# Front phase of the hybrid block: batched gate and forget logits, early half of the pool projection, new homes for PSUM and staging tiles

A Trainium2 kernel in Tile, reviewed for correctness before it was run.

## The reference

~~~python
import jax, jax.numpy as jnp
from jax import lax
import numpy as np
D_MODEL = 1024
BATCH = 1
SEQ = 1024
DEPTH = 1
CHUNK = 64
Q_BLOCK = 128
EPS = 1e-6
POOL_WIDTH = D_MODEL // 4
POOL_WINDOWS = (2, 4, 8, 16)
POOL_GROUPS = len(POOL_WINDOWS)
POOL_GROUP = POOL_WIDTH // POOL_GROUPS
GLA_WIDTH = D_MODEL // 4
GLA_HEADS = 4
GLA_HEAD_DIM = GLA_WIDTH // GLA_HEADS
GLA_GATE_RANK = 16
GLA_TAU = 16.0
FOX_WIDTH = D_MODEL - POOL_WIDTH - GLA_WIDTH
FOX_HEAD_DIM = 64
FOX_HEADS = FOX_WIDTH // FOX_HEAD_DIM
D_FF = ((-(-8 * D_MODEL // 3)) + 255) // 256 * 256
IN_SIZES = (POOL_WIDTH,
            GLA_WIDTH, GLA_WIDTH, GLA_WIDTH, GLA_WIDTH,
            GLA_GATE_RANK,
            FOX_WIDTH, FOX_WIDTH, FOX_WIDTH,
            FOX_HEADS)
IN_WIDTH = sum(IN_SIZES)
kernel_name = "hybrid_pool_gla_fox_block"
def _split_points():
    pts, acc = [], 0
    for s in IN_SIZES[:-1]:
        acc += s
        pts.append(acc)
    return pts
def rmsnorm(x, g):
    x32 = x.astype(jnp.float32)
    y = x32 * lax.rsqrt(jnp.mean(x32 * x32, axis=-1, keepdims=True) + EPS) * g.astype(jnp.float32)
    return y.astype(x.dtype)
def pool_mixer(u, w_pool, pool_scale):
    B, T, _ = u.shape
    u32 = u.astype(jnp.float32)
    cs = jnp.cumsum(u32, axis=1)
    cs_pad = jnp.concatenate([jnp.zeros((B, 1, POOL_WIDTH), jnp.float32), cs], axis=1)
    t1 = jnp.arange(1, T + 1)
    means = []
    for gi, w in enumerate(POOL_WINDOWS):
        lo, hi = gi * POOL_GROUP, (gi + 1) * POOL_GROUP
        lagged = jnp.concatenate([jnp.zeros((B, w - 1, POOL_GROUP), jnp.float32),
                                  cs_pad[:, :T - w + 1, lo:hi]], axis=1)
        cnt = jnp.minimum(t1, w).astype(jnp.float32)
        means.append((cs[:, :, lo:hi] - lagged) / cnt[None, :, None])
    d = (jnp.concatenate(means, axis=-1) - u32).astype(u.dtype)
    d = d.reshape(B, T, POOL_GROUPS, POOL_GROUP)
    y = jnp.einsum('btgc,gcd->btgd', d, w_pool).reshape(B, T, POOL_WIDTH)
    return y * pool_scale
def gla_mixer(q, k, v, g, a_low, w_a_up, b_a, gla_gn):
    B, T, _ = q.shape
    H, Dh, C = GLA_HEADS, GLA_HEAD_DIM, CHUNK
    NC = T // C
    def heads(z):
        return z.astype(jnp.float32).reshape(B, NC, C, H, Dh).transpose(0, 3, 1, 2, 4)
    log_a = jax.nn.log_sigmoid(jnp.einsum('btr,rd->btd', a_low.astype(jnp.float32),
                                          w_a_up.astype(jnp.float32)) + b_a.astype(jnp.float32)) / GLA_TAU
    qh = heads(q) * (Dh ** -0.5)
    kh, vh, la = heads(k), heads(v), heads(log_a)
    bcum = jnp.cumsum(la, axis=3)
    b_last = bcum[:, :, :, -1:, :]
    ref = bcum[:, :, :, C // 2 - 1:C // 2, :]
    q_in = qh * jnp.exp(bcum - ref)
    k_in = kh * jnp.exp(ref - bcum)
    causal = jnp.tril(jnp.ones((C, C), dtype=bool))
    att = jnp.where(causal, jnp.einsum('bhncd,bhnsd->bhncs', q_in, k_in), 0.0)
    o_intra = jnp.einsum('bhncs,bhnse->bhnce', att, vh)
    kv = jnp.einsum('bhncd,bhnce->bhnde', kh * jnp.exp(b_last - bcum), vh)
    dec = jnp.exp(b_last[:, :, :, 0, :])
    def step(S, inp):
        kv_n, dec_n = inp
        return dec_n[..., None] * S + kv_n, S
    S0 = jnp.zeros((B, H, Dh, Dh), jnp.float32)
    _, S_prev = lax.scan(step, S0, (kv.transpose(2, 0, 1, 3, 4), dec.transpose(2, 0, 1, 3)))
    S_prev = S_prev.transpose(1, 2, 0, 3, 4)
    o_inter = jnp.einsum('bhncd,bhnde->bhnce', qh * jnp.exp(bcum), S_prev)
    o = o_intra + o_inter
    o = o * lax.rsqrt(jnp.mean(o * o, axis=-1, keepdims=True) + EPS)
    o = o.transpose(0, 2, 3, 1, 4).reshape(B, T, GLA_WIDTH) * gla_gn.astype(jnp.float32)
    return (o * jax.nn.silu(g.astype(jnp.float32))).astype(q.dtype)
def fox_mixer(q, k, v, f_logit, b_f):
    B, T, _ = q.shape
    H, Dh = FOX_HEADS, FOX_HEAD_DIM
    nb = T // Q_BLOCK
    def heads(z):
        return z.astype(jnp.float32).reshape(B, T, H, Dh).transpose(0, 2, 1, 3)
    qh = heads(q) * (Dh ** -0.5)
    kh, vh = heads(k), heads(v)
    logf = jax.nn.log_sigmoid(f_logit.astype(jnp.float32) + b_f.astype(jnp.float32))
    F = jnp.cumsum(logf, axis=1).transpose(0, 2, 1)
    q_blocks = qh.reshape(B, H, nb, Q_BLOCK, Dh).transpose(2, 0, 1, 3, 4)
    F_blocks = F.reshape(B, H, nb, Q_BLOCK).transpose(2, 0, 1, 3)
    kpos = jnp.arange(T)
    def block(args):
        qb, Fb, i = args
        s = jnp.einsum('bhqd,bhkd->bhqk', qb, kh) + Fb[..., None] - F[:, :, None, :]
        qpos = i * Q_BLOCK + jnp.arange(Q_BLOCK)
        s = jnp.where(kpos[None, :] <= qpos[:, None], s, -jnp.inf)
        p = jax.nn.softmax(s, axis=-1)
        return jnp.einsum('bhqk,bhkd->bhqd', p, vh)
    o = lax.map(block, (q_blocks, F_blocks, jnp.arange(nb)))
    return o.transpose(1, 0, 3, 2, 4).reshape(B, T, FOX_WIDTH).astype(q.dtype)
def setup_inputs(seed: int = 0) -> dict:
    key = jax.random.key(seed)
    ks = jax.random.split(key, 16)
    f32 = jnp.float32
    nrm = lambda k, shape: jax.random.normal(k, shape, f32)
    return {
        "x": nrm(ks[0], (BATCH, SEQ, D_MODEL)),
        "ln1": 1.0 + 0.02 * nrm(ks[1], (DEPTH, D_MODEL)),
        "w_in": nrm(ks[2], (DEPTH, D_MODEL, IN_WIDTH)) * D_MODEL ** -0.5,
        "w_pool": nrm(ks[3], (DEPTH, POOL_GROUPS, POOL_GROUP, POOL_GROUP)) * POOL_GROUP ** -0.5,
        "pool_scale": 0.5 + 0.1 * nrm(ks[4], (DEPTH, POOL_WIDTH)),
        "w_a_up": nrm(ks[5], (DEPTH, GLA_GATE_RANK, GLA_WIDTH)) * GLA_GATE_RANK ** -0.5,
        "b_a": 0.1 * nrm(ks[6], (DEPTH, GLA_WIDTH)),
        "gla_gn": 1.0 + 0.02 * nrm(ks[7], (DEPTH, GLA_WIDTH)),
        "b_f": 3.0 + 0.5 * nrm(ks[8], (DEPTH, FOX_HEADS)),
        "w_o": nrm(ks[9], (DEPTH, D_MODEL, D_MODEL)) * D_MODEL ** -0.5,
        "ln2": 1.0 + 0.02 * nrm(ks[10], (DEPTH, D_MODEL)),
        "w_gu": nrm(ks[11], (DEPTH, D_MODEL, 2 * D_FF)) * D_MODEL ** -0.5,
        "w_down": nrm(ks[12], (DEPTH, D_FF, D_MODEL)) * D_FF ** -0.5,
        "ln_f": 1.0 + 0.02 * nrm(ks[13], (D_MODEL,)),
    }
def reference(x, ln1, w_in, w_pool, pool_scale, w_a_up, b_a, gla_gn, b_f, w_o, ln2, w_gu, w_down, ln_f):
    pts = _split_points()
    for l in range(DEPTH):
        h = rmsnorm(x, ln1[l])
        z = jnp.einsum('btd,de->bte', h, w_in[l])
        u_pool, gq, gk, gv, gg, ga, fq, fk, fv, ff = jnp.split(z, pts, axis=-1)
        y_pool = pool_mixer(u_pool, w_pool[l], pool_scale[l])
        y_gla = gla_mixer(gq, gk, gv, gg, ga, w_a_up[l], b_a[l], gla_gn[l])
        y_fox = fox_mixer(fq, fk, fv, ff, b_f[l])
        mix = jnp.concatenate([y_pool.astype(x.dtype), y_gla.astype(x.dtype), y_fox.astype(x.dtype)], axis=-1)
        x = x + jnp.einsum('btd,de->bte', mix, w_o[l])
        h = rmsnorm(x, ln2[l])
        gate, up = jnp.split(jnp.einsum('btd,df->btf', h, w_gu[l]), 2, axis=-1)
        x = x + jnp.einsum('btf,fd->btd', jax.nn.silu(gate) * up, w_down[l])
    return rmsnorm(x, ln_f)
_drawn_inputs = setup_inputs
def setup_inputs(seed=0):
    import zlib
    import numpy as np
    out = dict(_drawn_inputs(seed))
    spreads = {}
    factors = {'ln1': 3.421, 'b_a': 3.95, 'gla_gn': 8.0, 'ln2': 4.235, 'ln_f': 7.515, 'pool_scale': 2.876}
    for name, (base, spread) in spreads.items():
        noise = np.random.default_rng([zlib.crc32(name.encode()), seed]).standard_normal(out[name].shape)
        drawn = base * np.exp(spread * noise) if base else spread * noise
        out[name] = __import__('jax').numpy.asarray(drawn.astype(out[name].dtype))
    for name, factor in factors.items():
        out[name] = (out[name] * factor).astype(out[name].dtype)
    return out
~~~

## The kernel before

This version passed the check below.

Parts that the change does not touch are left out, as marked.

~~~python
from contextlib import ExitStack
import numpy as np
import concourse.bass as bass
import concourse.tile as tile
from concourse import mybir
from concourse._compat import with_exitstack
F32 = mybir.dt.float32
F32R = mybir.dt.float32r
BF16 = mybir.dt.bfloat16
I8 = mybir.dt.int8
AF = mybir.ActivationFunctionType
ALU = mybir.AluOpType
AX = mybir.AxisListType
T = 1024
D = 1024
P = 128
NT = T // P
NK = D // P
NF = 22
EPS = 1e-6
NSLOT = 33
AHEAD = 3
LAST = 3
BANKS = {"s": 3, "pt": 2, "o": 1, "gm": 2}
RINGS = {"p": 6, "pp": 3, "fb": 2, "wr": 2, "w": 4}
@with_exitstack
def tile_hybrid_block(ctx: ExitStack, tc, x, w_fv, w_gv, w_zt, w_o, w_gu, w_down, ln, w_pool, w_a3, chans, b_f, consts, out):
    nc = tc.nc
    ACT, DVE, POOL, PE, SP = nc.scalar, nc.vector, nc.gpsimd, nc.tensor, nc.sync
    big = ctx.enter_context(tc.tile_pool(name="big", bufs=1))
    cst = ctx.enter_context(tc.tile_pool(name="cst", bufs=1))
    sml = ctx.enter_context(tc.tile_pool(name="sml", bufs=12))
    dpool = ctx.enter_context(tc.tile_pool(name="dp", bufs=1, space=bass.MemoryType.DRAM))
    rng = ctx.enter_context(tc.tile_pool(name="rng", bufs=1))
    idle = list(range(NSLOT))
    where = {}
    rings, n_ = {}, NSLOT
    for tag_, len_ in RINGS.items():
        rings[tag_] = list(range(n_, n_ + len_))
        n_ += len_
    def G(name, dtype=F32):
        i = idle.pop(0)
        t_ = big.tile([P, 1024], dtype, tag=f"g{i}", name=name)
        where[name] = i
        return t_
    def free(*names):
        for n in names:
            idle.append(where.pop(n))
    def R(name, dtype=F32, tag="p"):
        i = rings[tag].pop(0)
        rings[tag].append(i)
        return big.tile([P, 1024], dtype, tag=f"g{i}", name=name)
    def S(name, cols=1, dtype=F32):
        return sml.tile([P, cols], dtype, tag=f"s{cols}", name=name)
    def f(ap):
        return ap.bitcast(F32)
    ident = cst.tile([P, P], F32, name="ident")
    misc = G("misc")
    cc, wpb, a3 = misc[:, 0:290], misc[:, 290:546].rearrange("p (j e) -> p j e", j=2), misc[0:48, 546:802]
    rc16, invw = cc[:, 256:288], cc[:, 288:290]
    ch = cst.tile([P, 6], F32, name="ch")
    bfc = cst.tile([8, 1], F32, name="bfc")
    identb = cst.tile([P, P], BF16, name="identb")
    maskb = cst.tile([P, P], BF16, name="maskb")
    gmask = cst.tile([P, P], I8, name="gmask")
    mhalf = cst.tile([P, 16], F32, name="mhalf")
    wa = G("wa", F32R)[0:48, 0:256]
    Ft = cst.tile([P, 64], F32, name="Ft")
    POOL.memset(mhalf, -0.5)
    ACT.preload_act_table_set("natural_log_exp_and_others")
    def rstd_of(ss, n, name):
        w = ss.shape[1]
        v = S(f"{name}_v", w)
        DVE.tensor_scalar(out=v, in0=ss, scalar1=1.0 / n, scalar2=EPS, op0=ALU.mult, op1=ALU.add)
        r = S(f"{name}_r", w)
        POOL.tensor_tensor(out=r, in0=v, in1=mhalf[:, 0:w], op=ALU.pow)
        return r
    def rstd_D(ms, parts, name):
        v, r = S(f"{name}_v"), S(f"{name}_r")
        extra = ms[:, 1:2] if parts == 2 else 0.0
        DVE.tensor_scalar(out=v, in0=ms[:, 0:1], scalar1=extra, scalar2=EPS, op0=ALU.add, op1=ALU.add)
        POOL.tensor_tensor(out=r, in0=v, in1=mhalf[:, 0:1], op=ALU.pow)
        return r
    pst = ctx.enter_context(tc.tile_pool(name="pst", bufs=1, space=bass.MemoryType.PSUM))
    def PS(tag, name):
        return pst.tile([P, 512], F32, tag=tag, name=name, bufs=BANKS[tag])
    def split_w(src, raw, hi, lo, n, eng):
        SP.dma_start(raw[:, 0:n], src)
        ACT.activation(hi[:, 0:n], raw[:, 0:n], AF.Copy)
        eng.tensor_tensor(out=lo[:, 0:n], in0=raw[:, 0:n], in1=f(hi[:, 0:n]), op=ALU.subtract)
        return hi, lo
    def load_w(src, name, n=1024, eng=None):
        raw, (hi, lo) = R(f"{name}r", tag="wr"), (R(f"{name}{h}", F32R, tag="w") for h in "hl")
        return split_w(src, raw, hi, lo, n, eng or DVE)
    def load_g(src, name, n=1024, eng=None, tag="wr"):
        if tag in rings:
            raw, own = R(f"{name}r", tag=tag), False
        else:
            raw, own = G(f"{name}r"), True
        r = split_w(src, raw, G(f"{name}h", F32R), G(f"{name}l", F32R), n, eng or DVE)
        if own:
            free(f"{name}r")
        return r
    def half(name, dtype=F32):
        return rng.tile([P, 512], dtype, tag="tmp", name=name, bufs=2)
    def gemm(ps, terms):
        n, last = 0, 3 * len(terms) - 1
        for (ah, al), (bh, bl) in terms:
            for a, b in ((ah, bh), (ah, bl), (al, bh)):
                PE.matmul(ps, a, b, start=(n == 0), stop=(n == last))
                n += 1
    def new_T(name):
        return [[[G(f"{name}{k}_{c}_{h}", F32R).rearrange("p (k t) -> p k t", k=2) for h in range(2)] for c in range(2)]
                for k in range(4)]
    def names_T(name):
        return [f"{name}{k}_{c}_{h}" for k in range(4) for c in range(2) for h in range(2)]
    def norm_T(src, gain, hT, tb, name, sq, pts, parts=1):
        ss = S(f"{name}ss{tb}", 2)
        cols = [slice(i * D // parts, (i + 1) * D // parts) for i in range(parts)]
        for i, c in enumerate(cols):
            ACT.activation(sq[:, c], src[:, c], AF.Square, scale=D ** -0.5, accum_out=ss[:, i:i + 1])
        r = rstd_D(ss, parts, f"{name}{tb}")
        for c in cols:
            DVE.scalar_tensor_tensor(out=sq[:, c], in0=src[:, c], scalar=r[:, 0:1], in1=gain[:, c], op0=ALU.mult, op1=ALU.mult)
        c, o = tb // 4, slice((tb % 4) * P, (tb % 4) * P + P)
        for half in range(2):
            pt = pts[half]
            for j in range(4):
                k = 4 * half + j
                PE.transpose(pt[:, j * P:(j + 1) * P], sq[:, k * P:(k + 1) * P], ident)
            for j in range(2):
                hi, lo = hT[2 * half + j][c]
                pv = pt[:, 2 * j * P:(2 * j + 2) * P].rearrange("p (k t) -> p k t", k=2)
                ACT.activation(hi[:, :, o], pv, AF.Copy)
                DVE.tensor_tensor(out=lo[:, :, o], in0=pv, in1=f(hi[:, :, o]), op=ALU.subtract)
    def tok(hT, k, tb):
        o = slice((tb % 4) * P, (tb % 4) * P + P)
        return tuple(t_[:, k % 2, o] for t_ in hT[k // 2][tb // 4])
    def chunk(hT, k, c):
        return tuple(t_[:, k % 2, :] for t_ in hT[k // 2][c])
    hT = new_T("hT")
    ln1 = G("ln1b")
    POOL.dma_start(ln1, ln[0:1, :].broadcast_to([P, D]))
    xt = [R(f"x{tb}", tag="p" if tb < 6 else "pp") for tb in range(NT)]
    for c in range(2):
        SP.dma_start(xt[0][:, c * 512:c * 512 + 512], x[0:P, c * 512:c * 512 + 512])
    SP.dma_start(ident, consts[:, 0:128])
    gvw = []
    def load_gv():
        for i in range(3):
            n = 280 * (3 if i < 2 else 2)
            gvw.append(load_g(w_gv[:, 840 * i:840 * i + n], f"wgv{i}", n, tag="wr" if i < 2 else "pp"))
            if i == 0:
                SP.dma_start(xt[1], x[P:2 * P, :])
        for tb in range(2, NT):
            SP.dma_start(xt[tb], x[tb * P:(tb + 1) * P, :])
        SP.dma_start(bfc, b_f)
    gv = [G(f"gv{i}") for i in range(2)]
    fx = G("fx")
    aT = G("aT", F32R)
    for tb in range(NT):
        norm_T(xt[tb], ln1, hT, tb, "n1", R(f"n1sq{tb}", tag="fb"), [PS("s", f"n1s{tb}"), PS("pt", f"n1t{tb}")],
               2 if tb == 0 else 1)
        if tb == 0:
            load_gv()
        ps = PS("gm", f"psg{tb}")
        gemm(ps[:, 0:280], [(tok(hT, k, tb), tuple(w_[:, (k % 3) * 280:(k % 3) * 280 + 280] for w_ in gvw[k // 3]))
                            for k in range(NK)])
        tsl = slice(tb * P, (tb + 1) * P)
        ACT.activation(gv[tb // 4][:, (tb % 4) * 256:(tb % 4 + 1) * 256], ps[:, 0:256], AF.Copy)
        g3 = half(f"g3_{tb}", F32R)[:, 0:56]
        ACT.activation(g3[:, 0:16], ps[:, 264:280], AF.Copy)
        DVE.tensor_tensor(out=g3[:, 16:32], in0=ps[:, 264:280], in1=f(g3[:, 0:16]), op=ALU.subtract)
        DVE.tensor_copy(g3[:, 32:48], f(g3[:, 0:16]))
        g4 = f(g3[:, 48:56])
        DVE.tensor_copy(g4, ps[:, 256:264])
        pa = PS("o", f"pa{tb}")
        PE.transpose(pa[0:48, 0:P], f(g3[:, 0:48]), ident)
        PE.transpose(pa[0:8, P:2 * P], g4, ident)
        ACT.activation(aT[0:48, tsl], pa[0:48, 0:P], AF.Copy)
        DVE.tensor_scalar(out=fx[0:8, tsl], in0=pa[0:8, P:2 * P], scalar1=bfc[:, 0:1], scalar2=None, op0=ALU.add)
    SP.dma_start(cc, consts[:, 128:418])
    SP.dma_start(a3, w_a3)
    SP.dma_start(ch, chans)
    SP.dma_start(wpb, w_pool)
    POOL.tensor_copy(identb, ident)
    POOL.tensor_copy(maskb, cc[:, 0:128])
    POOL.tensor_copy(gmask, cc[:, 128:256])
    DVE.tensor_copy(wa, a3)
    DVE.tensor_tensor(out=wa[32:48, :], in0=a3[32:48, :], in1=f(wa[32:48, :]), op=ALU.subtract)
    free("ln1b", *[f"wgv{i}{h}" for i in range(3) for h in "hl"])
    def log_sigmoid(items):
        for xv, _, t in items:
            DVE.scalar_tensor_tensor(out=t, in0=xv, scalar=-1.0, in1=xv, op0=ALU.mult, op1=ALU.min)
            ACT.activation(t, t, AF.Exp)
        for xv, dst, t in items:
            ACT.activation(t, t, AF.Ln, bias=1.0)
            DVE.scalar_tensor_tensor(out=dst, in0=xv, scalar=0.0, in1=t, op0=ALU.min, op1=ALU.subtract)
    def project(ct, name):
        hi, lo = load_w(w_zt[:, ct, :], name, eng=POOL)
        for c in range(2):
            ps = PS("gm", f"{name}p{c}")
            gemm(ps, [((hi[:, k * P:(k + 1) * P], lo[:, k * P:(k + 1) * P]), chunk(hT, k, c)) for k in range(NK)])
            yield slice(c * 512, c * 512 + 512), ps
    mixd = dpool.tile([7, P, T], F32, name="mixd")
    last_mix = []
    Fd = dpool.tile([8, T], F32, name="Fd")
    e3 = lambda t: t.rearrange("p (n c) -> p n c", c=64)
    reset = G("reset")
    DVE.memset(reset, 1.0)
    DVE.memset(e3(reset)[:, :, 0:1], 0.0)
    decs, bcs = [], []
    def decays():
        las = []
        for j in range(2):
            la = R(f"la{j}")
            for c in range(2):
                csl = slice(c * 512, c * 512 + 512)
                ps = PS("s", f"pla{j}_{c}")
                PE.matmul(ps, wa[:, j * P:(j + 1) * P], aT[0:48, csl], start=True, stop=True)
                DVE.tensor_scalar(out=la[:, csl], in0=ps, scalar1=ch[:, 2 + j:3 + j], scalar2=None, op0=ALU.add)
            las.append(la)
        lft = R("lft")
        log_sigmoid([(la, la, R(f"lat{j}", tag="pp")) for j, la in enumerate(las)] + [(fx[0:8], fx[0:8], lft[0:8])])
        for j, la in enumerate(las):
            bc = G(f"bc{j}")
            DVE.tensor_tensor_scan(out=bc, data0=reset, data1=la, initial=0.0, op0=ALU.mult, op1=ALU.add)
            bcs.append(bc)
        ones, Fc = R("ones"), R("Fc")
        DVE.memset(ones[0:8], 1.0)
        DVE.tensor_tensor_scan(out=Fc[0:8], data0=ones[0:8], data1=fx[0:8], initial=0.0, op0=ALU.mult, op1=ALU.add)
        SP.dma_start(Fd, Fc[0:8])
        pf = PS("o", "pf")
        for tb in range(NT):
            PE.transpose(pf[:, tb * 8:(tb + 1) * 8], Fc[0:8, tb * P:(tb + 1) * P], ident[0:8, 0:8])
        DVE.tensor_copy(Ft, pf[:, 0:64])
        free("fx")
    def gla_qk(j):
        bc = bcs[j]
        b3 = e3(bc)
        dc = cst.tile([P, 16], F32, name=f"dec{j}")
        decs.append(dc)
        ACT.activation(dc, b3[:, :, 63], AF.Exp, scale=1.0 / 16)
        d1, d2, eq = G(f"d1_{j}"), R(f"d2_{j}"), G(f"eq{j}")
        POOL.tensor_tensor(out=e3(d1), in0=b3, in1=b3[:, :, 31:32].broadcast_to([P, 16, 64]), op=ALU.subtract)
        POOL.tensor_tensor(out=e3(d2), in0=b3[:, :, 63:64].broadcast_to([P, 16, 64]), in1=b3, op=ALU.subtract)
        ACT.activation(eq, d1, AF.Exp, scale=1.0 / 16)
        ACT.activation(d1, d1, AF.Exp, scale=-1.0 / 16)
        ACT.activation(d2, d2, AF.Exp, scale=1.0 / 16)
        ACT.activation(bc, bc, AF.Exp, scale=1.0 / 16)
        k_, q_ = R(f"gk{j}"), R(f"gq{j}")
        for csl, ps in project(8 + 2 * j, f"zgk{j}"):
            ACT.activation(k_[:, csl], ps, AF.Copy)
        DVE.tensor_tensor(out=d2, in0=k_, in1=d2, op=ALU.mult)
        DVE.tensor_tensor(out=d1, in0=k_, in1=d1, op=ALU.mult)
        for csl, ps in project(9 + 2 * j, f"zgq{j}"):
            ACT.activation(q_[:, csl], ps, AF.Copy, scale=0.125)
        DVE.tensor_tensor(out=eq, in0=q_, in1=eq, op=ALU.mult)
        POOL.tensor_tensor(out=bc, in0=q_, in1=bc, op=ALU.mult)
        kt = G(f"k2t{j}")
        for h in range(2):
            pt = PS("pt", f"pk{j}_{h}")
            for i in range(4):
                tb = 4 * h + i
                PE.transpose(pt[:, i * P:(i + 1) * P], d2[:, tb * P:(tb + 1) * P], ident)
            ACT.activation(kt[:, h * 512:(h + 1) * 512], pt, AF.Copy)
        return eq, d1, bc, kt
    def gla_state(j, kt):
        St = G(f"St{j}")
        POOL.memset(St[:, 0:64], 0.0)
        ps = [PS("s", f"pkv{j}_{q}") for q in range(2)]
        for n in range(15):
            tb, r = n // 2, slice(64 * (n % 2), 64 * (n % 2) + 64)
            o = ps[n % 2][:, (n // 2) * 64:(n // 2) * 64 + 64]
            for a in range(2):
                PE.matmul(o[64 * a:64 * a + 64], kt[r, tb * P + 64 * a:tb * P + 64 * a + 64],
                          gv[tb // 4][r, (tb % 4) * 256 + (2 * j + a) * 64:(tb % 4) * 256 + (2 * j + a + 1) * 64],
                          start=True, stop=True)
        for n in range(15):
            o = ps[n % 2][:, (n // 2) * 64:(n // 2) * 64 + 64]
            DVE.scalar_tensor_tensor(out=St[:, (n + 1) * 64:(n + 2) * 64], in0=St[:, n * 64:(n + 1) * 64],
                                     scalar=decs[j][:, n:n + 1], in1=o, op0=ALU.mult, op1=ALU.add)
        free(f"k2t{j}")
        return St
    attb = [G(f"attb{i}") for i in range(2)]
    for t_ in attb:
        DVE.memset(t_, 0.0)
    def gla_out(j, qi, ki, qe, St):
        sg = R(f"sg{j}")
        for csl, ps in project(12 + j, f"zgg{j}"):
            ACT.activation(sg[:, csl], ps, AF.Silu)
        y = R(f"gy{j}")
        for c in range(2):
            pat = [PS("pt", f"pat{j}_{c}_{a}") for a in range(2)]
            po = [PS("s", f"po{j}_{c}_{a}") for a in range(2)]
            ab = attb[c]
            for i in range(4):
                tb = 4 * c + i
                tsl = slice(tb * P, (tb + 1) * P)
                for a in range(2):
                    r = slice(64 * a, 64 * a + 64)
                    PE.matmul(pat[a][:, i * P:(i + 1) * P], ki[r, tsl], qi[r, tsl], start=True, stop=True)
            for a in range(2):
                DVE.copy_predicated(ab[:, a * 512:(a + 1) * 512].rearrange("p (m t) -> p m t", t=P),
                                    gmask.rearrange("p (o t) -> p o t", o=1).broadcast_to([P, 4, P]),
                                    pat[a].rearrange("p (m t) -> p m t", t=P))
            for i in range(4):
                tb = 4 * c + i
                for a in range(2):
                    r = slice(64 * a, 64 * a + 64)
                    h = 2 * j + a
                    o = po[a][:, i * 64:i * 64 + 64]
                    PE.matmul(o, ab[:, (4 * a + i) * P:(4 * a + i + 1) * P], gv[c][:, i * 256 + h * 64:i * 256 + (h + 1) * 64],
                              start=True, stop=False)
                    for q in range(2):
                        n = 2 * tb + q
                        PE.matmul(o[64 * q:64 * q + 64], qe[r, n * 64:(n + 1) * 64], St[r, n * 64:(n + 1) * 64],
                                  start=False, stop=True)
            pv = [t_[:, 0:256].rearrange("p (i e) -> p i e", e=64) for t_ in po]
            on = R(f"on{j}_{c}", tag="pp")
            o4 = on[:, 0:512].rearrange("p (i a e) -> p a i e", i=4, a=2)
            for a in range(2):
                ACT.activation(o4[:, a], pv[a], AF.Square)
            ss = S(f"gss{j}{c}", 8)
            DVE.tensor_reduce(out=ss.rearrange("p (a i) -> p a i", a=2), in_=o4, axis=AX.X, op=ALU.add)
            r4 = rstd_of(ss, 64, f"gn{j}{c}")
            r5 = r4.rearrange("p (a i o) -> p a i o", a=2, o=1)
            for a in range(2):
                DVE.tensor_tensor(out=o4[:, a], in0=pv[a], in1=r5[:, a].broadcast_to([P, 4, 64]), op=ALU.mult)
            pt = PS("o", f"pot{j}_{c}")
            csl = slice(c * 512, c * 512 + 512)
            for i in range(4):
                PE.transpose(pt[:, i * P:(i + 1) * P], on[:, i * P:(i + 1) * P], ident)
            DVE.scalar_tensor_tensor(out=y[:, csl], in0=pt, scalar=ch[:, j:j + 1], in1=sg[:, csl], op0=ALU.mult, op1=ALU.mult)
        SP.dma_start(mixd[2 + j], y)
        free(f"d1_{j}", f"eq{j}", f"bc{j}", f"St{j}")
    def pool_in(j):
        u = G(f"u{j}")
        for csl, ps in project(14 + j, f"zp{j}"):
            ACT.activation(u[:, csl], ps, AF.Copy)
        return u
    def pool_tile(j, u):
        def shifted(src, k, name, rows=slice(0, 128)):
            d = R(name)
            DVE.tensor_copy(d[rows, 0:k], src[rows, 0:k])
            DVE.tensor_tensor(out=d[rows, k:T], in0=src[rows, k:T], in1=src[rows, 0:T - k], op=ALU.add)
            return d
        up = slice(64, 128)
        s = shifted(u, 1, f"ps2_{j}")
        if j == 0:
            s2 = shifted(s, 2, "ps4_0", up)
        else:
            s = shifted(s, 2, "ps4_1")
            s = shifted(s, 4, "ps8_1")
            s2 = shifted(s, 8, "ps16_1", up)
        DVE.tensor_copy(s[up], s2[up])
        d = R(f"pd{j}")
        DVE.scalar_tensor_tensor(out=d, in0=s, scalar=invw[:, j:j + 1], in1=u, op0=ALU.mult, op1=ALU.subtract)
        DVE.tensor_tensor(out=s[:, 0:16], in0=s[:, 0:16], in1=rc16[:, 16 * j:16 * j + 16], op=ALU.mult)
        DVE.tensor_tensor(out=d[:, 0:16], in0=s[:, 0:16], in1=u[:, 0:16], op=ALU.subtract)
        y = R(f"py{j}")
        for c in range(2):
            csl = slice(c * 512, c * 512 + 512)
            ps = PS("s", f"py{j}_{c}")
            PE.matmul(ps, wpb[:, j, :], d[:, csl], start=True, stop=True)
            ACT.activation(y[:, csl], ps, AF.Copy, scale=ch[:, 4 + j:5 + j])
        SP.dma_start(mixd[j], y)
        free(f"u{j}")
    def fox_values(q):
        V = [[G(f"v{2 * q + j}_{i}", F32R).rearrange("p (t h s e) -> p t h s e", t=4, h=2, s=2) for i in range(2)] for j in range(2)]
        ws = [load_w(w_fv[:, q, i * 1024:(i + 1) * 1024], f"wfv{q}_{i}", eng=POOL) for i in range(2)]
        for tb in range(NT):
            ps = PS("gm", f"psv{q}_{tb}")
            gemm(ps[:, 0:256], [(tok(hT, k, tb), tuple(w_[:, (k % 4) * 256:(k % 4) * 256 + 256] for w_ in ws[k // 4]))
                                for k in range(NK)])
            for j in range(2):
                v_ = V[j][tb // 4][:, tb % 4]
                pv = ps[:, 128 * j:128 * j + 128].rearrange("p (h e) -> p h e", h=2)
                ACT.activation(v_[:, :, 0], pv, AF.Copy)
                DVE.tensor_tensor(out=v_[:, :, 1], in0=pv, in1=f(v_[:, :, 0]), op=ALU.subtract)
        return V
    def fox_qk(p):
        Q, K = ([G(f"{n}{p}_{a}", F32R) for a in range(2)] for n in "qk")
        kl = G(f"kl{p}", F32R)
        own = [slice(0, 64), slice(64, 128)]
        for csl, ps in project(2 * p, f"zq{p}"):
            for a in range(2):
                ACT.activation(Q[a][own[a], csl], ps[own[a]], AF.Copy, scale=0.125)
                DVE.scalar_tensor_tensor(out=Q[a][own[1 - a], csl], in0=ps[own[a]], scalar=0.125, in1=f(Q[a][own[a], csl]),
                                         op0=ALU.mult, op1=ALU.subtract)
        for csl, ps in project(2 * p + 1, f"zk{p}"):
            for a in range(2):
                ACT.activation(K[a][own[a], csl], ps[own[a]], AF.Copy)
                DVE.tensor_tensor(out=kl[own[a], csl], in0=ps[own[a]], in1=f(K[a][own[a], csl]), op=ALU.subtract)
                POOL.tensor_copy(K[a][own[1 - a], csl], f(K[a][own[a], csl]))
        return Q, K, kl
    def fox_item(p, a, m, ops, fb, V):
        Q, K, kl = ops[0][a], ops[1][a], ops[2]
        nm = f"{p}_{a}_{m}"
        rows = slice(64 * a, 64 * a + 64)
        Pb = []
        for i in range(2):
            qb = 2 * m + i
            W = P * (qb + 1)
            nh = 1 if W <= 512 else 2
            w = W // nh
            qs = slice(qb * P, (qb + 1) * P)
            mx, nb, l, rl = (S(f"{n_}{nm}_{i}") for n_ in ("mx", "nb", "l", "rl"))
            if m >= 2:
# ... lines 410 to 416 left out
            for h in range(nh):
                s = PS("s", f"s{nm}_{i}_{h}")
                ks = slice(h * w, (h + 1) * w)
                last = h == nh - 1
                PE.matmul(s[:, 0:w], Q[:, qs], K[:, ks], start=True, stop=False)
                PE.matmul(s[:, 0:w], Q[rows, qs], kl[rows, ks], start=False, stop=not last)
                if last:
                    PE.matmul(s[:, w - P:w], identb, maskb, start=False, stop=True)
                t_ = mx if last else S(f"mw{nm}_{i}")
                DVE.tensor_tensor_reduce(out=pb[:, ks], in0=s[:, 0:w], in1=fb[:, ks], scale=1.0, scalar=top,
                                         op0=ALU.subtract, op1=ALU.max, accum_out=t_)
                top = t_[:, 0:1]
            ft = Ft[:, qb * 8 + 2 * p + a:qb * 8 + 2 * p + a + 1]
            DVE.scalar_tensor_tensor(out=nb, in0=mx, scalar=ft, in1=ft, op0=ALU.add, op1=ALU.subtract, reverse1=True)
            ACT.activation(pb[:, 0:W], pb[:, 0:W], AF.Exp, bias=nb[:, 0:1], accum_out=l)
            DVE.reciprocal(rl, l)
            if i == 0:
                POOL.tensor_tensor(out=pb[:, 0:W], in0=pb[:, 0:W], in1=rl[:, 0:1].broadcast_to([P, W]), op=ALU.mult)
            else:
                DVE.tensor_scalar(out=pb[:, 0:W], in0=pb[:, 0:W], scalar1=rl[:, 0:1], scalar2=None, op0=ALU.mult)
            Pb.append(pb)
        o = PS("o", f"o{nm}")
        for n in range(m + 1):
            pt = PS("pt", f"pt{nm}_{n}")
            pp = R(f"pp{nm}_{n}", F32R, tag="pp")
            cut = P if n == m else 0
            for b in range(2):
                for i in range(b if cut else 0, 2):
                    o0 = 256 * b + P * i - cut * b
                    PE.transpose(pt[:, o0:o0 + P], Pb[i][:, (2 * n + b) * P:(2 * n + b + 1) * P], ident)
            w = 512 - cut
            ACT.activation(pp[:, 0:w], pt[:, 0:w], AF.Copy)
            DVE.tensor_tensor(out=pp[:, 512:512 + w], in0=pt[:, 0:w], in1=f(pp[:, 0:w]), op=ALU.subtract)
            for b in range(2):
                kb = 2 * n + b
# ... lines 452 to 458 left out
                for n_, args in enumerate((high, both) if last else (both, high)):
                    PE.matmul(*args, start=(kb == 0 and n_ == 0), stop=(last and n_ == 1))
        tmp = half(f"ot{nm}")
        ot, oy = tmp[0:64, 0:256], tmp[:, 256:512]
        ACT.activation(ot, o[64:128, 0:256], AF.Copy)
        DVE.tensor_tensor(out=oy[rows], in0=o[0:64, 0:256], in1=ot, op=ALU.add)
        if p < 3:
            SP.dma_start(mixd[4 + p, rows, m * 256:(m + 1) * 256], oy[rows])
        else:
            hi, lo = (last_mix[m % 2][rows, h, (m // 2) * 256:(m // 2 + 1) * 256] for h in range(2))
            ACT.activation(hi, oy[rows], AF.Copy)
            POOL.tensor_tensor(out=lo, in0=oy[rows], in1=f(hi), op=ALU.subtract)
    def fox_attend(p, ops, V):
        fbs = []
        for a in range(2):
            fb = R(f"fb{p}_{a}", tag="fb")
            SP.dma_start(fb, Fd[2 * p + a:2 * p + a + 1, :].broadcast_to([P, T]))
            fbs.append(fb)
        for a, m in ([(a, m) for a in range(2) for m in range(4)] if p < 3 else [(a, m) for m in (3, 1, 2, 0) for a in range(2)]):
            fox_item(p, a, m, ops, fbs[a], V)
    x3d = [dpool.tile([P, D], F32, name=f"x3d{tb}") for tb in range(NT)]
    def load_mix(k0, g):
        mixes = []
        for k in range(k0, k0 + 4):
            if k == 7:
                mixes.append(last_mix[g])
                free(f"mr6_{g}")
                break
            if k % 2 == 0:
                raw = G(f"mr{k}_{g}").rearrange("p (k c t) -> p k c t", k=2, c=2)
            t_ = G(f"mix{k}_{g}", F32R).rearrange("p (h t) -> p h t", h=2)
            src = raw[:, k % 2]
            SP.dma_start(src, mixd[k].rearrange("p (c g t) -> p c g t", c=2, g=2)[:, :, g])
            hi, lo = (t_[:, h].rearrange("p (c t) -> p c t", c=2) for h in range(2))
            ACT.activation(hi, src, AF.Copy)
            POOL.tensor_tensor(out=lo, in0=src, in1=f(hi), op=ALU.subtract)
            mixes.append(t_)
            if k % 2:
                free(f"mr{k - 1}_{g}")
        return mixes
    def out_proj(tb, x2, mixes, ws, name):
        o0 = (tb // 4) * 256 + (tb % 2) * P
        for nh in range(2):
            ns = slice(nh * 512, nh * 512 + 512)
            ps = PS("gm", f"{name}{tb}_{nh}")
            gemm(ps, [((t_[:, 0, o0:o0 + P], t_[:, 1, o0:o0 + P]), (wh[:, ns], wl[:, ns])) for t_, (wh, wl) in zip(mixes, ws)])
            DVE.tensor_tensor(out=x2[:, ns], in0=ps, in1=x2[:, ns], op=ALU.add)
    decays()
    free("aT", "reset", "wa")
    us = [pool_in(j) for j in range(2)]
    g0 = gla_qk(0)
    g1 = gla_qk(1)
    pool_tile(1, us[1])
    pool_tile(0, us[0])
    free("misc")
    st0 = gla_state(0, g0[3])
    st1 = gla_state(1, g1[3])
    V = fox_values(0)
    gla_out(0, g0[0], g0[1], g0[2], st0)
    gla_out(1, g1[0], g1[1], g1[2], st1)
    ops = fox_qk(0)
    free("gv0", "gv1", "attb0", "attb1")
    for p in range(4):
        if p == 3:
            last_mix += [G(f"mix7_{g}", F32R).rearrange("p (h t) -> p h t", h=2) for g in range(2)]
        fox_attend(p, ops, V)
        done = [f"kl{p}"] + [f"{n}{p}_{a}" for n in "qk" for a in range(2)] + [f"v{p}_{i}" for i in range(2)]
        if p == 1:
            V = fox_values(1)
            free(*[done.pop() for _ in range(2)])
        if p < 3:
            ops = fox_qk(p + 1)
        if p == 2:
            free(*names_T("hT"))
        if p < 3:
            free(*done)
    ws = [load_g(w_o[k * P:(k + 1) * P, :], f"wo{k}", eng=POOL) for k in range(4)]
    xs = {}
    for g in range(2):
        mixes = load_mix(0, g)
        for tb in (2 * g, 2 * g + 1, 2 * g + 4, 2 * g + 5):
            xs[tb] = G(f"xa{tb}")
            SP.dma_start(xs[tb], x[tb * P:(tb + 1) * P, :])
            out_proj(tb, xs[tb], mixes, ws, "pxa")
        free(*[f"mix{k}_{g}" for k in range(4)])
    free(*[f"wo{k}{h}" for k in range(4) for h in "hl"], *done)
    ws = [load_w(w_o[(4 + k) * P:(5 + k) * P, :], f"wo{4 + k}") for k in range(2)]
    ws += [load_g(w_o[k * P:(k + 1) * P, :], f"wo{k}") for k in range(6, 8)]
    for tag in ("p", "pp", "fb"):
        idle.extend(rings.pop(tag))
    ln2 = G("ln2b")
    POOL.dma_start(ln2, ln[1:2, :].broadcast_to([P, D]))
    raw = [[G(f"hr{q}_{kp}").rearrange("p (k t) -> p k t", k=2) for kp in range(2)] for q in range(4)]
    def norm2(tb, x2):
# ... lines 553 to 556 left out
        DVE.scalar_tensor_tensor(out=sq, in0=x2, scalar=r[:, 0:1], in1=ln2, op0=ALU.mult, op1=ALU.mult)
        o = slice((tb % 4) * P, (tb % 4) * P + P)
        for half in range(2):
            pt = PS("pt", f"n2pt{tb}_{half}")
            for k in range(4):
                PE.transpose(pt[:, k * P:(k + 1) * P], sq[:, (4 * half + k) * P:(4 * half + k + 1) * P], ident)
            for kp in range(2):
                ACT.activation(raw[2 * (tb // 4) + half][kp][:, :, o],
                               pt[:, 2 * kp * P:(2 * kp + 2) * P].rearrange("p (k t) -> p k t", k=2), AF.Copy)
        free(f"n2sq{tb}")
    mixes = [load_mix(4, g) for g in (1, 0)][::-1]
    for tb in (2, 3, 6, 7, 0, 1, 4, 5):
        g = (tb // 2) % 2
        out_proj(tb, xs[tb], mixes[g], ws, "pxb")
        SP.dma_start(x3d[tb], xs[tb])
        norm2(tb, xs[tb])
        free(f"xa{tb}")
# ... lines 574 to 577 left out
    hA = {}
    def left(i, in0, in1=None, op=None):
        hA[i] = []
        for kp in range(2):
            hi, lo = (G(f"hA{i}_{kp}{h}", F32R).rearrange("p (k t) -> p k t", k=2) for h in "hl")
            src = raw[in0][kp]
            if in1 is not None:
                t_ = G(f"hs{i}{kp}").rearrange("p (k t) -> p k t", k=2)
                DVE.tensor_tensor(out=t_, in0=src, in1=raw[in1][kp], op=op)
                src = t_
                free(f"hs{i}{kp}")
            ACT.activation(hi, src, AF.Copy)
            DVE.tensor_tensor(out=lo, in0=src, in1=f(hi), op=ALU.subtract)
            hA[i].append((hi, lo))
    cd = dpool.tile([7, NF // 2, P, 512], F32, name="cd")
    def right(fi):
        g_, u_ = G(f"wg{fi}"), G(f"wu{fi}")
        e1, e2 = (POOL if fi < 2 else DVE), DVE
        SP.dma_start(g_, w_gu[:, fi, 0, :])
        SP.dma_start(u_, w_gu[:, fi, 1, :])
        b11, b21, b12, b22 = g_[:, 0:512], g_[:, 512:1024], u_[:, 0:512], u_[:, 512:1024]
        ops = {}
        for i, in0, in1, op in ((3, b12, b22, ALU.subtract), (5, b22, None, None), (4, b21, b11, ALU.subtract), (1, b11, b22, ALU.add),
                                (2, b11, None, None), (7, b21, b22, ALU.add), (6, b11, b12, ALU.add)):
            w_ = G(f"wr{fi}_{i}", F32R)
            hi, lo = w_[:, 0:512], w_[:, 512:1024]
            if in1 is None:
                src = in0
            else:
                src = half(f"ws{fi}_{i}")
                e1.tensor_tensor(out=src, in0=in0, in1=in1, op=op)
            ACT.activation(hi, src, AF.Copy)
            e2.tensor_tensor(out=lo, in0=src, in1=f(hi), op=ALU.subtract)
            ops[i] = (hi, lo)
# ... lines 612 to 662 left out
    LEFT = (1, 2, 3, 6, 4, 5, 7)
# ... lines 664 to 685 left out
    RIGHT = {1: (B11, B22, ALU.add), 2: (B11,), 3: (B12, B22, ALU.subtract), 4: (B21, B11, ALU.subtract), 5: (B22,),
             6: (B11, B12, ALU.add), 7: (B21, B22, ALU.add)}
    ORDER = (3, 5, 4, 1, 2, 7, 6)
# ... lines 689 to 755 left out
    DEST = {1: ((0, 0, 1), (1, 1, 1)), 2: ((1, 0, 1), (1, 1, -1)), 3: ((0, 1, 1), (1, 1, 1)), 4: ((0, 0, 1), (1, 0, 1)),
# ... lines 757 to 775 left out
    def add_down(i, t, bank):
# ... lines 777 to 790 left out
        elif i == 6:
            square(4 + t, 1, bank)
            final(4 + t)
    def products(n, ts, banks):
        i, j0, nj = items[n]
        (ah, al), (bh, bl) = ready[n]
# ... lines 797 to 820 left out
_INS = ["x", "w_fv", "w_gv", "w_zt", "w_o", "w_gu", "w_down", "ln", "w_pool", "w_a3", "chans", "b_f", "consts"]
# ... lines 822 to 866 left out
def kernel(**inputs):
# ... lines 868 to 872 left out
    for name in _INS:
        arrays[f"in_{name}_dram"] = data[name]
        args.append(nc.dram_tensor(f"in_{name}_dram", data[name].shape, mybir.dt.from_np(data[name].dtype), kind="ExternalInput").ap())
    args.append(nc.dram_tensor("out_0_dram", (T, D), F32, kind="ExternalOutput").ap())
# ... lines 877 to 881 left out
~~~

## The change

The change shortens the first phase. The gate and forget-logit columns of each token block are staged in `gz`, then split, transposed and copied out four blocks at a time through `g72` and one `o` bank, instead of block by block. The pool projections become generators, so their first halves can run after block 3 and fill the tensor engine while the remaining blocks are normalised. PSUM tags are reassigned so that `gm` stays free for those projections, and the `ln1` load moves to the SP queue.

~~~diff
--- before.py
+++ after.py
@@ -58,9 +58,9 @@
     misc = G("misc")
     cc, wpb, a3 = misc[:, 0:290], misc[:, 290:546].rearrange("p (j e) -> p j e", j=2), misc[0:48, 546:802]
     rc16, invw = cc[:, 256:288], cc[:, 288:290]
     ch = cst.tile([P, 6], F32, name="ch")
-    bfc = cst.tile([8, 1], F32, name="bfc")
+    bfc = cst.tile([72, 1], F32, name="bfc")
     identb = cst.tile([P, P], BF16, name="identb")
     maskb = cst.tile([P, P], BF16, name="maskb")
     gmask = cst.tile([P, P], I8, name="gmask")
     mhalf = cst.tile([P, 16], F32, name="mhalf")
@@ -137,14 +137,27 @@
         o = slice((tb % 4) * P, (tb % 4) * P + P)
         return tuple(t_[:, k % 2, o] for t_ in hT[k // 2][tb // 4])
     def chunk(hT, k, c):
         return tuple(t_[:, k % 2, :] for t_ in hT[k // 2][c])
+    def project(ct, name, eng=None):
+        hi, lo = load_w(w_zt[:, ct, :], name, eng=eng or POOL)
+        for c in range(2):
+            ps = PS("gm", f"{name}p{c}")
+            gemm(ps, [((hi[:, k * P:(k + 1) * P], lo[:, k * P:(k + 1) * P]), chunk(hT, k, c)) for k in range(NK)])
+            yield slice(c * 512, c * 512 + 512), ps
+    us = []
+    def pool_in(j, eng):
+        u = G(f"u{j}")
+        us.append(u)
+        for csl, ps in project(14 + j, f"zp{j}", eng):
+            ACT.activation(u[:, csl], ps, AF.Copy)
+            yield
     hT = new_T("hT")
     ln1 = G("ln1b")
-    POOL.dma_start(ln1, ln[0:1, :].broadcast_to([P, D]))
     xt = [R(f"x{tb}", tag="p" if tb < 6 else "pp") for tb in range(NT)]
     for c in range(2):
         SP.dma_start(xt[0][:, c * 512:c * 512 + 512], x[0:P, c * 512:c * 512 + 512])
+    SP.dma_start(ln1, ln[0:1, :].broadcast_to([P, D]))
     SP.dma_start(ident, consts[:, 0:128])
     gvw = []
     def load_gv():
         for i in range(3):
@@ -153,33 +166,44 @@
             if i == 0:
                 SP.dma_start(xt[1], x[P:2 * P, :])
         for tb in range(2, NT):
             SP.dma_start(xt[tb], x[tb * P:(tb + 1) * P, :])
-        SP.dma_start(bfc, b_f)
+        SP.dma_start(bfc[64:72], b_f)
     gv = [G(f"gv{i}") for i in range(2)]
     fx = G("fx")
     aT = G("aT", F32R)
+    gz = R("gz")[:, 0:192].rearrange("p (t e) -> p t e", e=24)
+    g72 = R("g72", F32R)[:, 0:576].rearrange("p (t e) -> p t e", e=72)
+    POOL.memset(f(g72), 0.0)
+    def logits(h):
+        ts = slice(4 * h, 4 * h + 4)
+        csl = slice(h * 512, h * 512 + 512)
+        ACT.activation(g72[:, ts, 0:16], gz[:, ts, 8:24], AF.Copy)
+        DVE.tensor_tensor(out=g72[:, ts, 16:32], in0=gz[:, ts, 8:24], in1=f(g72[:, ts, 0:16]), op=ALU.subtract)
+        ACT.activation(g72[:, ts, 32:48], gz[:, ts, 8:24], AF.Copy)
+        DVE.tensor_copy(f(g72[:, ts, 64:72]), gz[:, ts, 0:8])
+        pa = PS("o", f"pa{h}")
+        for i in range(4):
+            PE.transpose(pa[0:72, i * P:(i + 1) * P], f(g72[:, 4 * h + i, :]), ident)
+        ACT.activation(aT[0:48, csl], pa[0:48], AF.Copy)
+        DVE.tensor_scalar(out=fx[0:8, csl], in0=pa[64:72], scalar1=bfc[64:72, 0:1], scalar2=None, op0=ALU.add)
+    early = []
     for tb in range(NT):
-        norm_T(xt[tb], ln1, hT, tb, "n1", R(f"n1sq{tb}", tag="fb"), [PS("s", f"n1s{tb}"), PS("pt", f"n1t{tb}")],
+        norm_T(xt[tb], ln1, hT, tb, "n1", R(f"n1sq{tb}", tag="fb"), [PS("s", f"n1s{tb}"), PS("s", f"n1t{tb}")],
                2 if tb == 0 else 1)
         if tb == 0:
             load_gv()
-        ps = PS("gm", f"psg{tb}")
+        ps = PS("pt", f"psg{tb}")
         gemm(ps[:, 0:280], [(tok(hT, k, tb), tuple(w_[:, (k % 3) * 280:(k % 3) * 280 + 280] for w_ in gvw[k // 3]))
                             for k in range(NK)])
-        tsl = slice(tb * P, (tb + 1) * P)
         ACT.activation(gv[tb // 4][:, (tb % 4) * 256:(tb % 4 + 1) * 256], ps[:, 0:256], AF.Copy)
-        g3 = half(f"g3_{tb}", F32R)[:, 0:56]
-        ACT.activation(g3[:, 0:16], ps[:, 264:280], AF.Copy)
-        DVE.tensor_tensor(out=g3[:, 16:32], in0=ps[:, 264:280], in1=f(g3[:, 0:16]), op=ALU.subtract)
-        DVE.tensor_copy(g3[:, 32:48], f(g3[:, 0:16]))
-        g4 = f(g3[:, 48:56])
-        DVE.tensor_copy(g4, ps[:, 256:264])
-        pa = PS("o", f"pa{tb}")
-        PE.transpose(pa[0:48, 0:P], f(g3[:, 0:48]), ident)
-        PE.transpose(pa[0:8, P:2 * P], g4, ident)
-        ACT.activation(aT[0:48, tsl], pa[0:48, 0:P], AF.Copy)
-        DVE.tensor_scalar(out=fx[0:8, tsl], in0=pa[0:8, P:2 * P], scalar1=bfc[:, 0:1], scalar2=None, op0=ALU.add)
+        ACT.activation(gz[:, tb, :], ps[:, 256:280], AF.Copy)
+        if tb == 3:
+            early = [pool_in(j, DVE) for j in range(2)]
+            for e_ in early:
+                next(e_)
+            logits(0)
+    logits(1)
     SP.dma_start(cc, consts[:, 128:418])
     SP.dma_start(a3, w_a3)
     SP.dma_start(ch, chans)
     SP.dma_start(wpb, w_pool)
@@ -195,14 +219,8 @@
             ACT.activation(t, t, AF.Exp)
         for xv, dst, t in items:
             ACT.activation(t, t, AF.Ln, bias=1.0)
             DVE.scalar_tensor_tensor(out=dst, in0=xv, scalar=0.0, in1=t, op0=ALU.min, op1=ALU.subtract)
-    def project(ct, name):
-        hi, lo = load_w(w_zt[:, ct, :], name, eng=POOL)
-        for c in range(2):
-            ps = PS("gm", f"{name}p{c}")
-            gemm(ps, [((hi[:, k * P:(k + 1) * P], lo[:, k * P:(k + 1) * P]), chunk(hT, k, c)) for k in range(NK)])
-            yield slice(c * 512, c * 512 + 512), ps
     mixd = dpool.tile([7, P, T], F32, name="mixd")
     last_mix = []
     Fd = dpool.tile([8, T], F32, name="Fd")
     e3 = lambda t: t.rearrange("p (n c) -> p n c", c=64)
@@ -333,13 +351,8 @@
                 PE.transpose(pt[:, i * P:(i + 1) * P], on[:, i * P:(i + 1) * P], ident)
             DVE.scalar_tensor_tensor(out=y[:, csl], in0=pt, scalar=ch[:, j:j + 1], in1=sg[:, csl], op0=ALU.mult, op1=ALU.mult)
         SP.dma_start(mixd[2 + j], y)
         free(f"d1_{j}", f"eq{j}", f"bc{j}", f"St{j}")
-    def pool_in(j):
-        u = G(f"u{j}")
-        for csl, ps in project(14 + j, f"zp{j}"):
-            ACT.activation(u[:, csl], ps, AF.Copy)
-        return u
     def pool_tile(j, u):
         def shifted(src, k, name, rows=slice(0, 128)):
             d = R(name)
             DVE.tensor_copy(d[rows, 0:k], src[rows, 0:k])
@@ -504,9 +517,10 @@
             gemm(ps, [((t_[:, 0, o0:o0 + P], t_[:, 1, o0:o0 + P]), (wh[:, ns], wl[:, ns])) for t_, (wh, wl) in zip(mixes, ws)])
             DVE.tensor_tensor(out=x2[:, ns], in0=ps, in1=x2[:, ns], op=ALU.add)
     decays()
     free("aT", "reset", "wa")
-    us = [pool_in(j) for j in range(2)]
+    for e_ in early:
+        next(e_)
     g0 = gla_qk(0)
     g1 = gla_qk(1)
     pool_tile(1, us[1])
     pool_tile(0, us[0])
~~~

## The check

The check is the build for the chip, then a run in the instruction-level simulator with its race detector on. The run must end, and the outputs must be finite and agree with the reference within bounds. The ways it can end:

A. it passes
B. a data race: two accesses to the same memory (SBUF, PSUM or DRAM) that nothing orders, a PSUM bank conflict among them
C. a semaphore race: a wait that different increments can meet, or an increment or clear that is not ordered with a wait and can change what the wait sees
D. deadlock or hang: instructions wait on each other for ever, whether the build finds the cycle, the simulator stops, or the run times out
E. NaN or inf turns up in an output or on the way
F. wrong values: finite, but they differ from the reference by more than the check allows
G. a read of memory that was never written or still holds another tile's data, or an access out of bounds
H. the build refuses the kernel: no space, an operand or instruction that the hardware rules do not allow, or a check of the builder such as low-precision accumulation
I. the chip stops the program with an error

## The review, before the run

**Ring slots, the main risk.** `RINGS["p"]` has six entries, `g33` to `g38`, each a tag in `big` with `bufs=1`. The list `xt` takes all six for `x0` to `x5`, and `x6` and `x7` go to `pp`. The ring has then turned exactly once. `gz = R("gz")` therefore gets `g33`, the tag of `x0`, and `g72 = R("g72", F32R)` gets `g34`, the tag of `x1`.

- `g33`: `x0` is written by the two DMAs before the loop. Its last reader is `norm_T(xt[0], ...)`. The first write of `gz` is `ACT.activation(gz[:, tb, :], ps[:, 256:280], AF.Copy)` at tb = 0, after that reader. This order is sound.
- `g34`: the first write of `g72` is `POOL.memset(f(g72), 0.0)`, placed before the loop. The first write of `x1` is `SP.dma_start(xt[1], x[P:2 * P, :])` inside `load_gv()`, which runs at tb = 0, after the memset.

A slot is taken at a tile's first write, and tiles of one tag are first written in code order. So `g72` owns `g34` first, although `x1` was requested earlier by `tile()`. The DMA of `x1` must wait until every accessor of `g72` has finished. The last accessors are the transposes in `logits(1)`.

Those accessors in turn need `x1`:
- `logits(0)` reads `gz[:, 0:4, 8:24]`, which includes block 1.
- Block 1 of `gz` comes from `psg1`, whose gemm reads `tok(hT, k, 1)`.
- That part of `hT` is written by `norm_T(xt[1], ...)`, which reads `x1`.

The cycle is: `x1` DMA → release of `g72` → `logits` → `gz` block 1 → `norm_T` of block 1 → `x1` DMA. Reordering other ready work cannot break it, because `bufs=1` gives one slot and the accessors of `g72` depend on the data in `x1`. The scheduler should report this at build time.

**Other slots.** The `G` count at the new peak is misc, wa, 16 of hT, ln1b, gv0/1, fx, aT, six `wgv` halves and u0/u1. That is 31 of 33, so space is fine. After the frees the count at `gla_qk` equals the old one.

`wr` and `w` hold the two early projections: two raw tiles and four hi/lo tiles. No other `load_w` comes between the two `next(e_)` rounds.

**Generators.** The first `next` computes c = 0, which needs blocks 0–3. It runs after `norm_T` of block 3. The second `next` runs c = 1 after the loop, so `u` is complete before `pool_tile`. Leaving the generator unfinished at its second yield loses nothing.

**PSUM.** The tags use 3 + 2 + 1 + 2 = 8 banks, unchanged. `norm_T` takes two `s` tiles per block, `psg` alternates over two `pt` banks, `pa` fills one `o` bank with 4 × 128 columns, and the early gemms use `gm`. No group is held open across another request that it depends on.

**Layout.** `gz` columns 0:8 are the forget logits and 8:24 the gate, matching the old `ps` columns 256:264 and 264:280. `g72` holds hi, lo, hi, zeros in 48:64, and logits in 64:72. The memset covers the gap, so the transposes read no unwritten bytes. `pa[64:72]` and `bfc[64:72]` both start at partition 64, and `b_f` is loaded into exactly those rows. The output to `fx[0:8]` crosses partitions in the same way as the existing `oy[rows]` writes.

**Numerics.** The hi/lo split is the same arithmetic as before, so values would not move.

**DMA queue.** The `ln1` broadcast on SP is a plain load, which the Trainium skill page "DMA: Bandwidth & Descriptors" allows there.

The place that deserves the least trust is the `g72` memset, placed ahead of the first write to `x1` on the same tag.

Chances: A 9%, B 1%, C 1%, D 84%, E 0.5%, F 1%, G 1.5%, H 1.5%, I 0.5%.

Forecast: D.

## The result

The version deadlocked.

~~~text
DeadlockException: Deadlock detected!
Tile St0_1122 (needed by I-1123, InstMemset from kernel.py::288) is waiting for a slot of tag 'g31' of pool 'big' (bufs=1); all of that tag's slots are held by reset_671.
Tile x1_102 (needed by I-154, InstDMACopy from kernel.py::167) is waiting for a slot of tag 'g34' of pool 'big' (bufs=1); all of that tag's slots are held by g72_118.
Tile attb1_675 (needed by I-677, InstMemset from kernel.py::305) is waiting for a slot of tag 'g18' of pool 'big' (bufs=1); all of that tag's slots are held by ln1b_100.
Tile ones_719 (needed by I-721, InstMemset from kernel.py::248) is waiting for a slot of tag 'g38' of pool 'big' (bufs=1); all of that tag's slots are held by x5_106.
Tile xa0_4802 (needed by I-4803, InstDMACopy from kernel.py::555) is waiting for a slot of tag 'g15' of pool 'big' (bufs=1); all of that tag's slots are held by hT3_0_1_97.
Tile St1_1171 (needed by I-1172, InstMemset from kernel.py::288) is waiting for a slot of tag 'g1' of pool 'big' (bufs=1); all of that tag's slots are held by wa_77.
Tile zgk1r_945 (needed by I-948, InstDMACopy from kernel.py::88) is waiting for a slot of tag 'g44' of pool 'big' (bufs=1); all of that tag's slots are held by zgk0r_799.
Tile zgq1r_1005 (needed by I-1008, InstDMACopy from kernel.py::88) is waiting for a slot of tag 'g45' of pool 'big' (bufs=1); all of that tag's slots are held by zgq0r_859.
Tile zgk0h_800 (needed by I-803, InstActivation from kernel.py::89) is waiting for a slot of tag 'g46' of pool 'big' (bufs=1); all of that tag's slots are held by zp0h_362.
Tile zgq0h_860 (needed by I-863, InstActivation from kernel.py::89) is waiting for a slot of tag 'g48' of pool 'big' (bufs=1); all of that tag's slots are held by zp1h_395.
If the tiles on a line above must be live at the same time, raise bufs= for their tag or give some of them another tag.
  line 891, in kernel: with tile.TileContext(nc, schedule_with_timeline_sim=True) as tc:
~~~

## The repair

A later version passed the same check. Against the failing version:

~~~diff
--- before.py
+++ after.py
@@ -165,20 +165,20 @@
             gvw.append(load_g(w_gv[:, 840 * i:840 * i + n], f"wgv{i}", n, tag="wr" if i < 2 else "pp"))
             if i == 0:
                 SP.dma_start(xt[1], x[P:2 * P, :])
         for tb in range(2, NT):
             SP.dma_start(xt[tb], x[tb * P:(tb + 1) * P, :])
         SP.dma_start(bfc[64:72], b_f)
     gv = [G(f"gv{i}") for i in range(2)]
     fx = G("fx")
     aT = G("aT", F32R)
-    gz = R("gz")[:, 0:192].rearrange("p (t e) -> p t e", e=24)
-    g72 = R("g72", F32R)[:, 0:576].rearrange("p (t e) -> p t e", e=72)
+    gz = G("gz")[:, 0:192].rearrange("p (t e) -> p t e", e=24)
+    g72 = G("g72", F32R)[:, 0:576].rearrange("p (t e) -> p t e", e=72)
     POOL.memset(f(g72), 0.0)
     def logits(h):
         ts = slice(4 * h, 4 * h + 4)
         csl = slice(h * 512, h * 512 + 512)
         ACT.activation(g72[:, ts, 0:16], gz[:, ts, 8:24], AF.Copy)
         DVE.tensor_tensor(out=g72[:, ts, 16:32], in0=gz[:, ts, 8:24], in1=f(g72[:, ts, 0:16]), op=ALU.subtract)
         ACT.activation(g72[:, ts, 32:48], gz[:, ts, 8:24], AF.Copy)
         DVE.tensor_copy(f(g72[:, ts, 64:72]), gz[:, ts, 0:8])
         pa = PS("o", f"pa{h}")
@@ -197,18 +197,19 @@
                             for k in range(NK)])
         ACT.activation(gv[tb // 4][:, (tb % 4) * 256:(tb % 4 + 1) * 256], ps[:, 0:256], AF.Copy)
         ACT.activation(gz[:, tb, :], ps[:, 256:280], AF.Copy)
         if tb == 3:
             early = [pool_in(j, DVE) for j in range(2)]
             for e_ in early:
                 next(e_)
             logits(0)
     logits(1)
+    free("gz", "g72")
     SP.dma_start(cc, consts[:, 128:418])
     SP.dma_start(a3, w_a3)
     SP.dma_start(ch, chans)
     SP.dma_start(wpb, w_pool)
     POOL.tensor_copy(identb, ident)
     POOL.tensor_copy(maskb, cc[:, 0:128])
     POOL.tensor_copy(gmask, cc[:, 128:256])
     DVE.tensor_copy(wa, a3)
     DVE.tensor_tensor(out=wa[32:48, :], in0=a3[32:48, :], in1=f(wa[32:48, :]), op=ALU.subtract)
~~~

## Which parts matter

Each of these was run through the same check:

- only the part of the repair at lines 174 to 175 (from `gz = R("gz")[:, 0:192].rearrange("p (t e) -> p t e", e=24)`) of the failing version: was refused by the build ("IndexError: pop from empty list /   line 892, in kernel: tile_hybrid_block(tc, *args) /   line 530, in tile_hybrid_block: V = fox_values(0)")

## Why

The fault is the home given to one staging tile, together with the place of its first write. These are the lines:

- `g72 = R("g72", F32R)[:, 0:576].rearrange("p (t e) -> p t e", e=72)`
- `POOL.memset(f(g72), 0.0)`

The ring `p` has six entries, `g33` to `g38`, each a tag with one slot. `x0` to `x5` take them in that order, so the next two requests wrap round: `gz` gets `g33`, the tag of `x0`, and `g72` gets `g34`, the tag of `x1`.

In code order the holder comes first. The memset that first writes `g72` stands before the loop. The waiter comes later: `SP.dma_start(xt[1], x[P:2 * P, :])` sits in `load_gv()`, which is called in trip tb = 0. `x1` was requested before `g72`, but a slot is given at the first write, so `g72` takes `g34` and the load of `x1` must wait for its release. The tool says exactly this: "Tile x1_102 (needed by I-154, InstDMACopy from kernel.py::167) is waiting for a slot of tag 'g34'", held by `g72_118`.

`g72` is released only after its last accessor, the transposes in `logits(1)`. Before those, `logits(0)` reads `gz[:, ts, 8:24]` for blocks 0 to 3. Block 1 of `gz` comes from `psg1`, whose gemm reads block 1 of `hT`, and `norm_T(xt[1], ...)` makes that block from `x1`. So the load waits for a release that needs the load, and no reordering breaks the loop.

The other lines of the message fit as consequences. With block 1 of `hT` never made, normalisation stops, and so does the work that depends on it. For example, `ones` is the sixth ring request after `x5` (`gz`, `g72`, `la0`, `la1`, `lft`, `ones`), so it lands on `g38` and waits for `x5`, which is not consumed. `attb1` waits for `ln1b`, which the remaining blocks still need.

The repair takes `gz` and `g72` from `G` instead of `R`, so `g72` no longer shares a tag with an input tile that must load while it is live. That removes the cycle itself; it does not silence the check. At tb = 3 the generic slots are then exactly full: 31 plus these two makes 33 of `NSLOT = 33`.

`free("gz", "g72")` after `logits(1)` is needed for capacity. The two `G` lines alone were refused with "IndexError: pop from empty list" at `V = fox_values(0)`. By count, 28 slots are taken there in the repaired kernel, and `fox_values` asks for four more, making 32. With `gz` and `g72` still held it is 30 plus 4, one too many. The run of that part stopped before scheduling, so only the full repair shows the deadlock gone.

The evidence does not settle whether moving `g72` alone would do. `gz` looks harmless on `g33`, because `x0` is loaded before the loop and last read before the first write of `gz`, and the message names no waiter on `g33`. Moving only `g72` to `G` with its own free, or keeping the ring and placing the memset after `norm_T(xt[1], ...)`, might also serve. Both are not run.

The PSUM retagging, the generators, the `bfc` rows and the move of the `ln1` load stay in the passing version, so they are not enough to cause the failure.

## On a chip

The build stops in the scheduler, so no program reaches a chip and no harm there is shown. The cycle follows from the code's own data flow together with the one slot that `g72` and `x1` share, not from a checker rule alone: if the same waits were built by hand, the load of `x1` would never issue, which is the unsatisfiable set of waits that the Trainium skill page "Debugging Trainium Hangs" lists as a cause of hangs. No run above shows that case.

## The review in hindsight

The review was right in letter and in cause. The deciding step was to count the ring: `xt` uses all six `p` entries, so `g72` falls on the tag of `x1`. It then compared first writes instead of requests: "`g72` owns `g34` first, although `x1` was requested earlier by `tile()`."

It followed the holder's release back through `logits`, `gz` block 1 and `norm_T` of block 1 to the load of `x1`. It also cleared `gz` on `g33` by the same test, and the message has no waiter on `g33`. The tool named the same waiter, holder and tag.

Its count of 31 of 33 generic slots agrees with the repair, which fits two more tiles exactly. No real flaw shows.

## What to carry to other kernels

When a tile is added to a rotating ring of one-slot tags, count the ring position to learn which earlier tile it shares with, and compare the first writes of the two, not the order of their requests. An early memset of an accumulating or batched buffer claims the slot at that point; if the buffer's release depends on data that the other tile has yet to load, the build finds a deadlock. When such a tile is moved to a general pool, recount that pool through the later phases and free the tile after its last use, as the refused partial repair shows.
